# A change to a kernel

A Trainium2 kernel in raw Bass. Each change is traced through the code before it is run; then its result is given, and at the end why.

## The inputs

From the reference program:

~~~python
D_MODEL = 1024
BATCH = 1
SEQ = 1024
DEPTH = 1
DEC_BATCH = 1
DEC_SEQ = 64
PAST_LEN = 2048
CHUNK = 64
HEAD_DIM = 64
SWA_HEADS = 8
SWA_KV_HEADS = 2
SWA_GROUP = SWA_HEADS // SWA_KV_HEADS
WINDOW = 128
WIN_CHUNKS = WINDOW // CHUNK
BAND = (WIN_CHUNKS + 1) * CHUNK
FOX_HEADS = 8
FOX_BLOCK = 128
N_BUCKETS = 32
MAX_DISTANCE = 128
D_FF = -(-8 * D_MODEL // (3 * 256)) * 256
EPS = 1e-6
NEG = -1e30
SCALE = HEAD_DIM ** -0.5
FORGET_BIAS = 3.0
QA_W = SWA_HEADS * HEAD_DIM
KVA_W = SWA_KV_HEADS * HEAD_DIM
FOX_W = FOX_HEADS * HEAD_DIM
F_OFF = QA_W + 2 * KVA_W + 3 * FOX_W
N_IN = F_OFF + FOX_HEADS + 2 * D_MODEL
kernel_name = 'hybrid_swa_sink_fox_stream_step'
_drawn_inputs = setup_inputs
def setup_inputs(seed: int = 0) -> dict:
    key = jax.random.key(seed)
    ks = jax.random.split(key, 20)
    f32 = jnp.float32
    def nrm(k, shape, scale):
        return jax.random.normal(k, shape, f32) * scale
    x_prompt = nrm(ks[0], (BATCH, SEQ, D_MODEL), 1.0)
    x_sample = nrm(ks[1], (DEC_BATCH, DEC_SEQ, D_MODEL), 1.0)
    cache_swa_k = nrm(ks[2], (DEPTH, DEC_BATCH, WINDOW, SWA_KV_HEADS, HEAD_DIM), 1.0)
    cache_swa_v = nrm(ks[3], (DEPTH, DEC_BATCH, WINDOW, SWA_KV_HEADS, HEAD_DIM), 1.0)
    cache_fox_k = nrm(ks[4], (DEPTH, DEC_BATCH, PAST_LEN, FOX_HEADS, HEAD_DIM), 1.0)
    cache_fox_v = nrm(ks[5], (DEPTH, DEC_BATCH, PAST_LEN, FOX_HEADS, HEAD_DIM), 1.0)
    cache_fox_logf = jax.nn.log_sigmoid(FORGET_BIAS + nrm(ks[6], (DEPTH, DEC_BATCH, PAST_LEN, FOX_HEADS), 0.3))
    g_mix = 1.0 + nrm(ks[7], (DEPTH, D_MODEL), 0.02)
    w_in = nrm(ks[8], (DEPTH, D_MODEL, N_IN), D_MODEL ** -0.5)
    w_in = w_in.at[:, :, F_OFF:F_OFF + FOX_HEADS].multiply(0.1)
    b_in = nrm(ks[9], (DEPTH, N_IN), 0.02).at[:, F_OFF:F_OFF + FOX_HEADS].add(FORGET_BIAS)
    rel_bias = nrm(ks[10], (N_BUCKETS, SWA_HEADS), 0.1)
    sinks = nrm(ks[11], (DEPTH, SWA_HEADS), 0.5)
    w_oa = nrm(ks[12], (DEPTH, QA_W, D_MODEL), QA_W ** -0.5)
    w_ob = nrm(ks[13], (DEPTH, FOX_W, D_MODEL), FOX_W ** -0.5)
    w_out = nrm(ks[14], (DEPTH, D_MODEL, D_MODEL), D_MODEL ** -0.5)
    g_ffn = 1.0 + nrm(ks[15], (DEPTH, D_MODEL), 0.02)
    w_gu = nrm(ks[16], (DEPTH, D_MODEL, 2 * D_FF), D_MODEL ** -0.5)
    w_down = nrm(ks[17], (DEPTH, D_FF, D_MODEL), D_FF ** -0.5)
    g_final = 1.0 + nrm(ks[18], (D_MODEL,), 0.02)
    return {'x_prompt': x_prompt, 'x_sample': x_sample,
            'cache_swa_k': cache_swa_k, 'cache_swa_v': cache_swa_v,
            'cache_fox_k': cache_fox_k, 'cache_fox_v': cache_fox_v, 'cache_fox_logf': cache_fox_logf,
            'g_mix': g_mix, 'w_in': w_in, 'b_in': b_in, 'rel_bias': rel_bias, 'sinks': sinks,
            'w_oa': w_oa, 'w_ob': w_ob, 'w_out': w_out, 'g_ffn': g_ffn, 'w_gu': w_gu,
            'w_down': w_down, 'g_final': g_final}
def setup_inputs(seed=0):
    import zlib
    import numpy as np
    out = dict(_drawn_inputs(seed))
    spreads = {}
    factors = {'cache_fox_logf': 64.0,
     'g_mix': 2.847,
     'rel_bias': 8.0,
     'sinks': 64.0,
     'g_ffn': 3.899,
     'g_final': 8.402}
    for name, (base, spread) in spreads.items():
        noise = np.random.default_rng([zlib.crc32(name.encode()), seed]).standard_normal(out[name].shape)
        drawn = base * np.exp(spread * noise) if base else spread * noise
        out[name] = __import__('jax').numpy.asarray(drawn.astype(out[name].dtype))
    for name, factor in factors.items():
        out[name] = (out[name] * factor).astype(out[name].dtype)
    return out
~~~

## The kernel

This version passes the check below. Parts that the changes do not touch are left out, as marked.

~~~python
from contextlib import ExitStack
import concourse.bass as bass
from concourse import mybir
F32 = mybir.dt.float32
F32R = mybir.dt.float32r
ALU = mybir.AluOpType
ACT = mybir.ActivationFunctionType
AX_X = mybir.AxisListType.X
P = 128
D = 1024
KD = D // P
SEQ, DEC, PAST = 1024, 64, 2048
T = SEQ + DEC
NPT = SEQ // P
NT = NPT + 1
HD = 64
CHUNK, WINDOW = 64, 128
FF = 2816
NFF = FF // P
EPS = 1e-6
NEG = -1e30
LOWEST = -3e38
SCALE = HD ** -0.5
N_BUCKETS, MAX_DISTANCE = 32, 128
QA, KA, VA, QB, KB, VB = 0, 4, 5, 6, 10, 14
NZ = 18
F_OFF = NZ * P
GATE_A = F_OFF + 8
GATE_B = GATE_A + D
N_IN = GATE_B + D
THIRDS = [(0, 384), (384, 768), (768, T)]
GROUPS = [(0, 4, 0, 512, [(0, 512)]), (4, 5, 512, 576, [(0, 288), (288, 576)])]
REL = 384
BLOCKS = [(KA, KA * P), (VA, VA * P)]
# ... lines 35 to 40 left out
NB = len(BLOCKS)
B_QA, B_KB, B_VB, B_QB, B_GATE = 2, 6, 10, 14, 18
N_DENSE = 3 * NB
EARLY = 18
CH_G = [NB, NB + 82]
OFF_C, OFF_D, OFF_E, OFF_F = 0, 8, 16, 60
N_STREAM = 136
N_UNITS = 140
def rows_of(t):
    return P if t < NPT else DEC
def pair_start(p):
    return 18 * p if p < 4 else 72 + 16 * (p - 4)
def is_tok(n):
    return B_KB <= n < B_QB
def is_saved(n):
    return n >= 2 and not B_VB <= n < B_QB
def saves(n):
    return sum(is_saved(m) for m in range(2, n + 1) if m % 2 == n % 2)
def piece_at(step):
    if step == -1:
        return EARLY - 1
    return EARLY + step // 2 if 0 <= step < N_STREAM and step % 2 == 0 else None
def block_of(p):
    return (p % 2, p // 2) if p < 6 else (p // 3, p % 3)
def bank_of(p):
    return p % 4 if p < 8 else p % 2
def build_program(nc, x_prompt, x_sample, cache_swa_k, cache_swa_v, cache_fox_k, cache_fox_v, cache_fox_logf,
# ... lines 68 to 95 left out
    zg_d = nc.dram_tensor("zg_d", [NB, P, T], F32, kind="Internal").ap()
    ab_d = nc.dram_tensor("ab_d", [2, P, KD, T], F32, kind="Internal").ap()
    negc_d = nc.dram_tensor("negc_d", [8, T + PAST], F32, kind="Internal").ap()
    relrow_d = nc.dram_tensor("relrow_d", [8, REL], F32, kind="Internal").ap()
    with ExitStack() as ctx:
        base = (nc.sbuf_base + 63) // 64 * 64
        cursor = [base]
        def place(name, shape, dt=F32, at=None):
            n = 4
            for s in shape[1:]:
                n *= s
            off = cursor[0] if at is None else at
            if at is None:
                cursor[0] += (n + 31) // 32 * 32
            return nc.alloc_sbuf_tensor_at(name, shape, dt, offset=off)
# ... lines 111 to 131 left out
        SPROB, PROBT, OTOK, OTH, OTL, STG = H0 + 104448, H0 + 112896, H0 + 121600, H0 + 122624, H0 + 126976, H0 + 131328
# ... lines 133 to 203 left out
        ps = ctx.enter_context(nc.psum_tensor("ps", [P, 8, 512], F32))
        sems = {}
        def sem(name):
            if name not in sems:
                sems[name] = ctx.enter_context(nc.semaphore(name))
            return sems[name]
# ... lines 210 to 221 left out
        def v8(t, s):
            return t[:, s, :].rearrange("p (k n) -> p k n", k=8)
        def v2(t, s):
            return t[:, s, :].rearrange("p (k n) -> p k n", k=2)
# ... lines 226 to 278 left out
        def pieces_before(p):
            return units[pair_start(p + 1) - 1]["piece1"]
        def emptied(g):
            return sem(("pt_act", "pt_dve")[g % 2]), g // 2 + 1
# ... lines 283 to 312 left out
        def norm_bank(t, q):
            return 6 - 2 * (t % 2) + q
        def score_room(u):
            if u["kind"] == "new":
                return sprob[:, :, :].rearrange("p b c -> p (b c)")
            return sprob[0:u["rows"], u["n"] % 2, :]
        def turned_at(u):
            return 0 if u["kind"] == "new" else (u["n"] % 2) * T
# ... lines 321 to 341 left out
            def hold():
                sp.sem_inc(sem("sp_hold"), 1)
            def load_chunk(n, slot, parts):
                if not isinstance(n, int) or n >= 2:
                    sp.wait_ge(w_lo_done, n - 1)
                    hold()
                for dst, src in parts:
                    sp.dma_start(dst, src).then_inc(w_landed[slot], 16)
            def cols8(view, slot, c0):
                r = v8(w_raw, slot)
                return [(r[:, 4 * h:4 * h + 4, :], view[:, 4 * h:4 * h + 4, bass.ds(c0, P)]) for h in range(2)]
            def rows2(view, slot, k0, c0):
                r = v2(w_raw, slot)
                return [(r[:, h:h + 1, :], view[:, bass.ds(k0 + h, 1), c0:c0 + 512]) for h in range(2)]
            def cols_ab(slot, j):
                r = v8(w_raw, slot)
                return [(r[:, 0:4, :], w_oa_v[:, :, P * j:P * j + P]), (r[:, 4:8, :], w_ob_v[:, :, P * j:P * j + P])]
            def load_block(n):
                if n < NB:
                    load_chunk(n, n % 2, cols8(w_in_v, n % 2, BLOCKS[n][1]))
                else:
                    load_chunk(n, n % 2, cols_ab(n % 2, n - NB))
            def load_x(t):
                if t >= 4:
                    sp.wait_ge(sem("xn_ready"), t - 3)
                src = xp[t] if t < NPT else xs_d
                sp.dma_start(xa[0:rows_of(t), t % 4, :], src).then_inc(sem(f"xa_landed{t % 4}"), 16)
            def saved_block(n):
                sp.wait_ge(sem(f"zg_saved{n % 2}"), 16 * saves(n))
            def load_twice(dst, n, cols, name):
                for e in range(2):
                    for half in range(2):
                        sp.dma_start(dst[64 * half:64 * half + 64, e, 0:cols.stop - cols.start], zg_d[n, 64 * e:64 * e + 64, cols]) \
                            .then_inc(sem(name), 16)
# ... lines 376 to 400 left out
            def load_cache(i):
                if i == 0:
                    sp.wait_ge(s_ready, pieces_before(6))
                else:
                    sp.wait_ge(misc_ready, turn_index[("cache", i - 1, 3)] + 1)
                sp.dma_start(kc_raw[:, :, :], ck_fox[:, :, P * i:P * i + P]).then_inc(sem("kc_landed"), 16)
# ... lines 407 to 426 left out
            def load_values(i):
                if i < 2:
                    sp.wait_ge(s_ready, pieces_before(7))
                else:
                    sp.wait_ge(o_ready, N_STREAM + i - 1)
                sp.dma_start(vc[i % 2][:, :, :], cv_fox[:, :, P * i:P * i + P]).then_inc(sem(f"vc_landed{i % 2}"), 16)
                sp.dma_start(vk_tok[:, i % 2, :], sv_fox[:, P * i:P * i + P]).then_inc(sem(f"vc_landed{i % 2}"), 16)
            def load_ab(g, part):
                _, _, tok0, ntok, _ = GROUPS[g]
                dst = rooms[g][("ab_a", "ab_b")[part]]
                for x in range(2):
                    sp.dma_start(dst[:, x, :, :].bitcast(F32), ab_d[x, :, 4 * part:4 * part + 4, tok0:tok0 + ntok]) \
                        .then_inc(sem(f"ab_landed{g}{part}"), 16)
            def load_gates(g, j):
                _, _, tok0, ntok, slices = GROUPS[g]
                if j >= 2:
                    sp.wait_ge(sem(f"c{g}_gated"), 2 * len(slices) * (j - 1))
                if g == 0:
                    saved_block(B_GATE + 2 * j)
                    saved_block(B_GATE + 2 * j + 1)
                sp.dma_start(rooms[g][f"g_in{j % 2}"][:, :, :],
                             zg_d[B_GATE + 2 * j:B_GATE + 2 * j + 2, :, tok0:tok0 + ntok].rearrange("b p t -> p b t")) \
                    .then_inc(sem(f"g_landed{g}{j % 2}"), 16)
# ... lines 450 to 578 left out
            def save_block(n):
                pool.wait_ge(z_evac, 3 * n + 3)
                pool.dma_start(zg_d[n], stg[:, n % 2, :]).then_inc(sem(f"zg_saved{n % 2}"), 16)
            def store_tok(ev):
                _, n, part = ev
                i = (n - B_KB) % 4
                cols = slice(P * i, P * i + P)
                prompt, new = (pk_fox, sk_fox) if n < B_VB else (pv_fox, sv_fox)
                pool.wait_ge(misc_done, turn_index[ev] + 1)
                if part < 2:
                    tiles = slice(4 * part, 4 * part + 4)
                    pool.dma_start(prompt[:, tiles, cols], tokst[:, tiles, :]).then_inc(sem(f"tok_stored_{'ab'[part]}"), 16)
                else:
                    pool.dma_start(new[:, cols], tokst[0:DEC, NPT, :]).then_inc(sem("tok_stored_s"), 16)
            def save_outputs(n, half):
                u = units[n]
                k, cols = u["pair"], slice(512 * half, 512 if half == 0 else T if u["pair"] < 4 else SEQ)
                pool.wait_ge(misc_done, turn_index[("ot", n)] + 1)
                for x, src in enumerate((ot_hi, ot_lo)):
                    pool.dma_start(ab_d[x, :, k, cols], src[:, cols].bitcast(F32)).then_inc(sem(f"ab_saved{half}"), 16)
            def save_new(s):
                pool.wait_ge(misc_done, turn_index[("ots", s)] + 1)
                for x, src in enumerate((ots_hi, ots_lo)):
                    for h in range(2):
                        pool.dma_start(ab_d[x, HD * h:HD * h + HD, 4 + s, SEQ:T], src[:, s % 2, HD * h:HD * h + HD].bitcast(F32)) \
                            .then_inc(sem(f"abs_saved{s % 2}"), 16)
# ... lines 605 to 642 left out
        def _(a):
            def split_hi(n, slot):
                m = (n - slot) // 2 if isinstance(n, int) else None
                a.wait_ge(w_landed[slot], 32 * (m + 1) if m is not None else 16 * (n - slot) + 32)
                if not isinstance(n, int) or n > NB + 1:
                    a.wait_ge(w_used, n - 1 - NB)
                elif n >= 2:
                    a.wait_ge(z_pe, 3 * (n - 1) if n >= 4 else 3 + n)
                nc.scalar.copy(w_hi[:, slot, :], w_raw[:, slot, :]).then_inc(w_hi_done, 1)
            def norm_square(x_ap, junk, R, tag, t):
                nc.scalar.activation(junk, x_ap, ACT.Square, accum_out=stat[0:R, t % 8, 0:1]) \
                    .then_inc(sem("squared"), 1)
            def norm_sqrt(R, tag, t):
                a.wait_ge(sem("recip"), normed[tag] + t + 1)
                nc.scalar.activation(stat[0:R, t % 8, 3:4], stat[0:R, t % 8, 2:3], ACT.Sqrt).then_inc(sem("rstd"), 1)
            def norm_hi(dst, R, tag, t, c0):
                for q in range(2):
                    a.wait_ge(sem("turned"), 2 * (turned[tag] + t) + q + 1)
                    nc.scalar.copy(dst[:, 4 * q:4 * q + 4, c0:c0 + R],
                                   ps[:, norm_bank(t, q), :].rearrange("p (k c) -> p k c", k=4)[:, :, 0:R]) \
                        .then_inc(sem("turned_hi"), 1)
            def square_a(t):
                R = rows_of(t)
                a.wait_ge(sem(f"xa_landed{t % 4}"), 16 * (t // 4 + 1))
                if t >= 2:
                    a.wait_ge(sem("turned"), 2 * (t - 1))
                norm_square(xa[0:R, t % 4, :], xn[0:R, t % 2, :], R, "a", t)
            def evac(p):
                n, s = block_of(p)
                c0, c1 = THIRDS[s]
                if s == 0 and n >= 4:
                    if is_saved(n - 2):
                        a.wait_ge(sem(f"zg_saved{n % 2}"), 16 * saves(n - 2))
                    if is_tok(n - 2):
                        a.wait_ge(misc_done, turn_index[("tok", n - 2, 2)] + 1)
                a.wait_ge(z_pe, p + 1)
                out = zkv[:, n, c0:c1] if n < 2 else stg[:, n % 2, c0:c1]
                col = BLOCKS[n][0]
                nc.scalar.activation(out, ps[:, bank_of(p), 0:c1 - c0], ACT.Identity, bias=bin_cols[:, col:col + 1]) \
                    .then_inc(z_evac, 1)
                if s == 2:
                    split_hi(n + 2, n % 2)
            def exp(n):
                u = units[n]
                R, W = u["rows"], u["width"]
                c = slice(n % 4, n % 4 + 1)
                a.wait_ge(m_ready, n + 1)
                if u["kind"] == "swa":
                    nc.scalar.activation(sinkexp[0:R, c], u["first"], ACT.Exp, bias=negm[0:R, c])
                probs = score_room(u)[:, 0:W]
                nc.scalar.activation(probs, probs, ACT.Exp, bias=negm[0:R, c], accum_out=rowsum[0:R, c]).then_inc(p_ready, 1)
            def turned_hi(ev):
                if ev[0] == "tok":
                    return
                a.wait_ge(misc_ready, turn_index[ev] + 1)
                if ev[0] == "ot":
                    u = units[ev[1]]
                    R, t, p = u["rows"], u["t"], u["pair"]
                    if p and t in (0, 4):
                        a.wait_ge(sem(f"ab_saved{t // 4}"), 32 * p)
                    ins = nc.scalar.copy(ot_hi[:, P * t:P * t + R], ps[:, 7, 0:R])
                elif ev[0] == "cache":
                    _, i, c = ev
                    for e in range(2):
                        rows = slice(64 * e, 64 * e + 64)
                        ins = nc.scalar.copy(ks[i % 2][rows, e, 512 * c:512 * c + 512], ps[rows, 7, :])
                else:
                    i = ev[1]
                    if i >= 2:
                        a.wait_ge(sem(f"abs_saved{i % 2}"), 64 * (i // 2))
                    ins = nc.scalar.copy(ots_hi[:, i % 2, :], ps[0:HD, 7, 0:P])
                ins.then_inc(misc_hi_done, 1)
            def stage_hi(what):
                kind, p = what[:2]
                if kind == "new":
                    i = p
                    a.wait_ge(sem("new_landed"), 128 * (i + 1))
                    if i:
                        a.wait_ge(s_ready, units[N_STREAM + i - 1]["piece1"])
                    nc.scalar.copy(ks[i % 2][:, :, PAST:], ks_new[:, :, :]).then_inc(new_hi_done, 1)
                    nc.scalar.mul(qs_hi[:, :, :], qs_raw[:, :, :], SCALE).then_inc(new_hi_done, 1)
                    return
                e, s = what[2], p % 2
                if kind == "k":
                    a.wait_ge(sem(f"k_landed{s}"), 64 * ((p - 4) // 2 + 1))
                    nc.scalar.copy(k_stack[s][:, e, :], kz[s][:, e, 0:SEQ]).then_inc(k_hi_done, 1)
                else:
                    a.wait_ge(sem(f"q_landed{s}"), 64 * (p // 2 + 1))
                    w = T if p < 4 else SEQ
                    if p >= 4:
                        a.wait_ge(k_lo_done, 2 * (p - 4) + 2)
                    nc.scalar.mul(q_hi[s][:, e, 0:w], qz[s][:, e, 0:w], SCALE).then_inc(q_hi_done, 1)
            square_a(0)
            for t in range(NT):
                norm_sqrt(rows_of(t), "a", t)
                if t + 1 < NT:
                    square_a(t + 1)
                if t >= 1:
                    norm_hi(h_hi, rows_of(t - 1), "a", t - 1, P * (t - 1))
                if t == 2 or t == 3:
                    split_hi(t - 2, t - 2)
                if t == 4:
                    a.wait_ge(small_landed, 16 * 8)
                    a.wait_ge(sem("wf_zero"), 1)
                    nc.scalar.copy(wf_s[:, :, 0:8], wf_raw[:, :, :]).then_inc(sem("wf_split"), 1)
                    a.wait_ge(sem("bin_ready"), 1)
                if t >= 6:
                    evac(t - 6)
            norm_hi(h_hi, rows_of(NT - 1), "a", NT - 1, P * (NT - 1))
            evac(3)
            a.wait_ge(consts_made, 3)
            nc.scalar.copy(ident_r[:, :], ident[:, :]).then_inc(sem("consts_act"), 1)
            nc.scalar.copy(causal_r[:, :], causal[:, :]).then_inc(sem("consts_act"), 1)
            for e in range(2):
                rows = slice(64 * e, 64 * e + 64)
                nc.scalar.copy(causal_s[rows, :], causal[rows, rows]).then_inc(sem("consts_act"), 1)
            evac(4)
            evac(5)
            a.wait_ge(sem("lf_step"), 1)
            nc.scalar.activation(expo[:, :], expo[:, :], ACT.Exp).then_inc(sem("lf_exp"), 1)
            a.wait_ge(sem("lf_step"), 2)
            nc.scalar.activation(logp[:, :], onep[:, :], ACT.Ln).then_inc(sem("lf_ln"), 1)
            a.wait_ge(z_evac, 6)
            for kv in range(2):
                rows = slice(64 * kv, 64 * kv + 64)
                nc.scalar.copy(ka_stack[rows, kv, 0:SEQ], zkv[rows, 0, 0:SEQ]).then_inc(sem("s_k_hi"), 1)
                nc.scalar.copy(ka_stack[rows, kv, SEQ + WINDOW:], zkv[rows, 0, SEQ:T]).then_inc(sem("s_k_hi"), 1)
            for p in range(6, 9):
                evac(p)
            a.wait_ge(sem("s_prep_pe"), 4)
            for kv in range(2):
                rows = slice(64 * kv, 64 * kv + 64)
                nc.scalar.copy(ka_stack[rows, kv, SEQ:SEQ + WINDOW], ps[rows, 7, 0:P]).then_inc(sem("s_k_hi"), 1)
            for p in range(9, 12):
                evac(p)
            stage_hi(("q", 0, 0))
            evac(12)
            stage_hi(("q", 0, 1))
            evac(13)
            evac(14)
            evac(15)
            exp(0)
            evac(16)
            for n in range(N_STREAM):
                if n + 1 < N_STREAM:
                    exp(n + 1)
                p = piece_at(n - 1)
                if p is not None:
                    evac(p)
                empty_groups(a, nc.scalar.copy, 0, units[n])
                for ev in turns_at[n]:
                    turned_hi(ev)
                for what in splits_at[n]:
                    stage_hi(what)
            exp(N_STREAM)
            evac(86)
            turned_hi(("ot", N_STREAM - 1))
            for s in range(4):
                d = 87 + 4 * s
                empty_groups(a, nc.scalar.copy, 0, units[N_STREAM + s])
                if s < 3:
                    turned_hi(("cache", s + 1, 0))
                evac(d)
                if s < 3:
                    turned_hi(("cache", s + 1, 1))
                    turned_hi(("cache", s + 1, 2))
                evac(d + 1)
                if s < 3:
                    turned_hi(("cache", s + 1, 3))
                turned_hi(("ots", s))
                if s < 3:
                    stage_hi(("new", s + 1))
                evac(d + 2)
                if s < 3:
                    exp(N_STREAM + s + 1)
                    evac(d + 3)
            for g, (t0, nt, tok0, ntok, slices) in enumerate(GROUPS):
                b = CH_G[g]
                r = rooms[g]
                x1, silu, act, as_hi, h2_hi = r["x1"], r["silu"], r["act"], r["as_hi"], r["h2_hi"]
                def gates(j):
                    a.wait_ge(sem(f"g_landed{g}{j % 2}"), 16 * (j // 2 + 1))
                    g_in = r[f"g_in{j % 2}"]
                    nc.scalar.activation(g_in[:, :, :], g_in[:, :, :], ACT.Sigmoid).then_inc(sem(f"gate{g}"), 1)
                def merged_hi(j):
                    a.wait_ge(sem(f"c{g}_sum"), j + 1)
                    nc.scalar.copy(r["mg_hi"][:, j, 0:ntok], r["tmp_b"][:, 0:ntok]).then_inc(sem(f"c{g}_hi"), 1)
                gates(0)
                for j in range(KD):
                    if g or j:
                        split_hi(b + j + 1, (j + 1) % 2)
                    if j:
                        merged_hi(j - 1)
                    if g == 1 and j < 2:
                        final_norm(range(0, 2) if j == 0 else range(2, GROUPS[0][1]))
                    if j + 1 < KD:
                        gates(j + 1)
                merged_hi(KD - 1)
                for half in range(2):
                    with a.Fori(0, 2) as i:
                        for q in range(2):
                            split_hi(b + OFF_D + 4 * half + 2 * i + q + 1, (q + 1) % 2)
                tag = f"d{g}"
                def square_d(t):
                    R = rows_of(t0 + t)
                    a.wait_ge(sem(f"{tag}_x1"), nt + t + 1)
                    if t >= 2:
                        a.wait_ge(sem("turned"), 2 * (turned[tag] + t - 1))
                    norm_square(x1[0:R, t, :], yn[0:R, t % 2, :], R, tag, t)
                if g == 1:
                    for parity in range(2):
                        a.wait_ge(sem(f"y_stored0{parity}"), 16 * ((GROUPS[0][1] + 1 - parity) // 2))
                square_d(0)
# ... lines 856 to 862 left out
                def e_block(f, n, par, first):
                    split_hi(n + 1, 1)
                    split_hi(n + 2, 0)
                    if not first:
                        a.wait_ge(sem(f"e{g}_act"), len(slices) * (f - 1))
                    for s, (c0, c1) in enumerate(slices):
                        nc.scalar.activation(silu[:, par, c0:c1], ps[:, 4 * par + s, 0:c1 - c0], ACT.Silu) \
                            .then_inc(sem(f"e{g}_silu"), 1)
# ... lines 871 to 875 left out
                def act_hi(m, kt, par, first):
                    if not first:
                        a.wait_ge(w_used, b + OFF_F + m - 1 - NB)
                    src = act[:, bass.ds(kt, 2), 0:ntok] if not isinstance(kt, int) else act[:, kt:kt + 2, 0:ntok]
                    nc.scalar.copy(as_hi[:, par, :, 0:ntok], src).then_inc(sem(f"f{g}_ahi"), 1)
# ... lines 881 to 893 left out
                def final_norm(tiles, g=g, t0=t0, nt=nt, x1=x1):
                    tag = f"y{g}"
                    def square_y(t):
                        R = rows_of(t0 + t)
                        a.wait_ge(sem(f"f{g}_evac"), nt + t + 1)
                        if t >= 2:
                            a.wait_ge(sem(f"y_stored{g}{t % 2}"), 16 * (t // 2))
                        norm_square(x1[0:R, t, :], yn[0:R, t % 2, :], R, tag, t)
# ... lines 902 to 910 left out
        def _(v):
            def split_lo(n, slot):
                v.wait_ge(w_hi_done, n + 1)
                nc.vector.tensor_tensor(w_lo[:, slot, :], w_raw[:, slot, :], w_hi[:, slot, :].bitcast(F32), ALU.subtract) \
                    .then_inc(w_lo_done, 1)
            def norm_recip(R, tag, t):
                s = stat[0:R, t % 8, :]
                v.wait_ge(sem("squared"), normed[tag] + t + 1)
                nc.vector.tensor_scalar(s[:, 1:2], s[:, 0:1], 1.0 / D, EPS, ALU.mult, ALU.add).then_inc(sem("mean"), 1)
                v.wait_ge(sem("mean"), normed[tag] + t + 1)
                nc.vector.reciprocal(s[:, 2:3], s[:, 1:2]).then_inc(sem("recip"), 1)
            def norm_scale(dst, x_ap, g_row, R, tag, t):
                v.wait_ge(sem("rstd"), normed[tag] + t + 1)
                nc.vector.scalar_tensor_tensor(out=dst, in0=x_ap, scalar=stat[0:R, t % 8, 3:4], in1=g_row[0:R, :],
                                               op0=ALU.mult, op1=ALU.mult).then_inc(sem("xn_ready" if tag[0] != "y" else "y_ready"), 1)
            def norm_lo(dst_lo, dst_hi, R, tag, t, c0):
                for q in range(2):
                    v.wait_ge(sem("turned_hi"), 2 * (turned[tag] + t) + q + 1)
                    nc.vector.tensor_tensor(dst_lo[:, 4 * q:4 * q + 4, c0:c0 + R],
                                            ps[:, norm_bank(t, q), :].rearrange("p (k c) -> p k c", k=4)[:, :, 0:R],
                                            dst_hi[:, 4 * q:4 * q + 4, c0:c0 + R].bitcast(F32), ALU.subtract) \
                        .then_inc(sem("turned_lo"), 1)
            def stack_lo(stack, src, e, cols, src_cols):
                hi, lo = slice(64 * e, 64 * e + 64), slice(64 - 64 * e, 128 - 64 * e)
                return nc.vector.tensor_tensor(stack[lo, e, cols], src(hi, src_cols), stack[hi, e, cols].bitcast(F32), ALU.subtract)
            def scaled_rest(out, x, hi):
                return nc.vector.scalar_tensor_tensor(out=out, in0=x, scalar=SCALE, in1=hi.bitcast(F32), op0=ALU.mult,
                                                      op1=ALU.subtract)
            def scores(n):
                u = units[n]
                R = u["rows"]
# ... lines 942 to 961 left out
            def chained(ins):
                chain[0] += 1
                ins.then_inc(sem("o_self"), 1)
                v.wait_ge(sem("o_self"), chain[0])
# ... lines 966 to 978 left out
                                                      None, ALU.mult)
                else:
                    ins = nc.vector.tensor_scalar(o_tok[0:R, tl, HD * e:HD * e + HD], ps[0:R, 6, 0:HD], rinv[0:R, c], None,
                                                  ALU.mult)
                ins.then_inc(o_evac, 1)
            def turned_lo(ev):
                if ev[0] == "tok":
                    _, n, part = ev
                    v.wait_ge(misc_ready, turn_index[ev] + 1)
                    if n > B_KB:
                        v.wait_ge(sem(f"tok_stored_{'abs'[part]}"), 16 * (n - B_KB))
                    if part < 2:
                        ins = nc.vector.tensor_copy(tokst[:, 4 * part:4 * part + 4, :], ps[:, 7, :].rearrange("p (t c) -> p t c", t=4))
                    else:
                        ins = nc.vector.tensor_copy(tokst[0:DEC, NPT, :], ps[0:DEC, 7, 0:P])
                    ins.then_inc(misc_done, 1)
                    return
                v.wait_ge(misc_hi_done, hi_index[ev] + 1)
                if ev[0] == "ot":
                    u = units[ev[1]]
                    R, t, p = u["rows"], u["t"], u["pair"]
                    if p and t in (0, 4):
                        v.wait_ge(sem(f"ab_saved{t // 4}"), 32 * p)
                    cols = slice(P * t, P * t + R)
                    ins = nc.vector.tensor_tensor(ot_lo[:, cols], ps[:, 7, 0:R], ot_hi[:, cols].bitcast(F32), ALU.subtract)
                elif ev[0] == "cache":
                    _, i, c = ev
                    for e in range(2):
                        ins = stack_lo(ks[i % 2], lambda rows, cc: ps[rows, 7, cc], e, slice(512 * c, 512 * c + 512), slice(0, 512))
                else:
                    i = ev[1]
                    ins = nc.vector.tensor_tensor(ots_lo[:, i % 2, :], ps[0:HD, 7, 0:P], ots_hi[:, i % 2, :].bitcast(F32), ALU.subtract)
                ins.then_inc(misc_done, 1)
            def stage_lo(what):
                kind, p = what[:2]
                upper = slice(64, 128)
                if kind == "new":
                    i = p
                    v.wait_ge(new_hi_done, 2 * i + 1)
                    nc.vector.tensor_tensor(ks[i % 2][upper, :, PAST:], ks_new[upper, :, :], ks[i % 2][upper, :, PAST:].bitcast(F32),
                                            ALU.subtract).then_inc(new_lo_done, 1)
                    v.wait_ge(new_hi_done, 2 * i + 2)
                    scaled_rest(qs_lo[:, :, :], qs_raw[:, :, :], qs_hi[:, :, :]).then_inc(new_lo_done, 1)
                    return
                e, s = what[2], p % 2
                if kind == "k":
                    v.wait_ge(k_hi_done, 2 * (p - 4) + e + 1)
                    nc.vector.tensor_tensor(k_stack[s][upper, e, :], kz[s][upper, e, 0:SEQ], k_stack[s][upper, e, :].bitcast(F32),
                                            ALU.subtract).then_inc(k_lo_done, 1)
                else:
                    v.wait_ge(q_hi_done, 2 * p + e + 1)
                    w = T if p < 4 else SEQ
                    scaled_rest(q_lo[s][:, e, 0:w], qz[s][:, e, 0:w], q_hi[s][:, e, 0:w]).then_inc(q_lo_done, 1)
            nc.vector.memset(one[:, :], 1.0).then_inc(sem("dve_fill"), 1)
            nc.vector.memset(wf_s[:, :, :].bitcast(F32), 0.0).then_inc(sem("wf_zero"), 1)
            norm_recip(P, "a", 0)
            v.wait_ge(gmix_landed, 16)
            for t in range(NT):
                R = rows_of(t)
                norm_scale(xn[0:R, t % 2, :], xa[0:R, t % 4, :], gmix_row, R, "a", t)
                if t + 1 < NT:
                    norm_recip(rows_of(t + 1), "a", t + 1)
                if t >= 1:
                    norm_lo(h_lo, h_hi, rows_of(t - 1), "a", t - 1, P * (t - 1))
                if t == 2 or t == 3:
                    split_lo(t - 2, t - 2)
                if t == 2:
                    v.wait_ge(sem("setup_pe"), 2)
                    nc.vector.tensor_copy(relrow[:, :], ps[0:8, 0, 0:REL]).then_inc(sem("relrow_ready"), 1)
                    nc.vector.tensor_copy(bin_cols[:, :], ps[:, 1, 0:34]).then_inc(sem("bin_ready"), 1)
                if t == 4:
                    v.wait_ge(sem("wf_split"), 1)
                    nc.vector.tensor_tensor(wf_s[:, :, 32:40], wf_raw[:, :, :], wf_s[:, :, 0:8].bitcast(F32), ALU.subtract) \
                        .then_inc(sem("wf_split"), 1)
            norm_lo(h_lo, h_hi, rows_of(NT - 1), "a", NT - 1, P * (NT - 1))
            for s, (c0, c1) in enumerate(THIRDS):
                v.wait_ge(sem("f_pe"), s + 1)
                nc.vector.tensor_copy(logp[:, c0:c1], ps[32:40, 4 + s, 0:c1 - c0]).then_inc(sem("f_part"), 1)
                v.wait_ge(sem("f_part"), s + 1)
                nc.vector.scalar_tensor_tensor(out=logit[:, c0:c1], in0=ps[0:8, 4 + s, 0:c1 - c0], scalar=bf_col[:, :],
                                               in1=logp[:, c0:c1], op0=ALU.add, op1=ALU.add).then_inc(sem("f_evac"), 1)
            v.wait_ge(sem("f_evac"), 3)
            nc.vector.scalar_tensor_tensor(out=expo[:, :], in0=logit[:, :], scalar=-1.0, in1=logit[:, :],
                                           op0=ALU.mult, op1=ALU.min).then_inc(sem("lf_step"), 1)
            v.wait_ge(sem("lf_exp"), 1)
            nc.vector.tensor_scalar(onep[:, :], expo[:, :], 1.0, None, ALU.add).then_inc(sem("lf_step"), 1)
            v.wait_ge(sem("lf_step"), 2)
            nc.vector.scalar_tensor_tensor(out=expo[:, :], in0=onep[:, :], scalar=1.0, in1=expo[:, :],
                                           op0=ALU.subtract, op1=ALU.subtract).then_inc(sem("lf_step"), 1)
            v.wait_ge(sem("lf_step"), 3)
            v.wait_ge(sem("lf_ln"), 1)
            nc.vector.tensor_tensor(logp[:, :], logp[:, :], expo[:, :], ALU.subtract).then_inc(sem("lf_step"), 1)
            v.wait_ge(sem("lf_step"), 4)
            nc.vector.scalar_tensor_tensor(out=lf_row[:, :], in0=logit[:, :], scalar=0.0, in1=logp[:, :],
                                           op0=ALU.min, op1=ALU.subtract).then_inc(sem("lf_ready"), 1)
            split_lo(2, 0)
            split_lo(3, 1)
            for n in range(4):
                v.wait_ge(sem("clf_pe"), n + 1)
                nc.vector.tensor_scalar(neglf[:, SEQ + 512 * n:SEQ + 512 * n + 512], ps[0:8, 4 + n, :], -1.0, None, ALU.mult) \
                    .then_inc(sem("neglf_made"), 1)
            v.wait_ge(sem("lf_ready"), 1)
            nc.vector.tensor_scalar(neglf[:, 0:SEQ], lf_row[:, 0:SEQ], -1.0, None, ALU.mult).then_inc(sem("neglf_made"), 1)
            nc.vector.tensor_scalar(neglf[:, SEQ + PAST:], lf_row[:, SEQ:T], -1.0, None, ALU.mult).then_inc(sem("neglf_made"), 1)
            v.wait_ge(sem("neglf_made"), 6)
            v.wait_ge(sem("dve_fill"), 1)
            for c0, c1 in ((0, SEQ), (SEQ, SEQ + PAST + DEC)):
                nc.vector.tensor_tensor_scan(neglf[:, c0:c1], one[0:8, :].broadcast_to([8, c1 - c0]), neglf[:, c0:c1],
                                             0.0, ALU.mult, ALU.add).then_inc(sem("scan"), 1)
            v.wait_ge(sem("scan"), 2)
            nc.vector.tensor_copy(rinv[0:8, 0:1], neglf[:, SEQ + PAST + DEC - 1:]).then_inc(sem("negc_ready"), 1)
            v.wait_ge(sem("negc_ready"), 1)
            nc.vector.tensor_scalar(neglf[:, SEQ:], neglf[:, SEQ:], rinv[0:8, 0:1], None, ALU.subtract) \
                .then_inc(sem("negc_ready"), 1)
            v.wait_ge(sem("lf_tok_pe"), 1)
            nc.vector.tensor_copy(lf_tok[:, 0:NPT * 8], ps[:, 4, 0:NPT * 8])
            nc.vector.tensor_copy(lf_tok[0:DEC, NPT * 8:], ps[0:DEC, 4, NPT * 8:NT * 8]).then_inc(sem("lf_tok_ready"), 1)
            for q in range(4):
                v.wait_ge(sem("bias_pe"), q + 1)
                nc.vector.tensor_copy(bias[:, 2 * q:2 * q + 2, :],
                                      ps[:, 5 + q % 3, :].rearrange("p (h j) -> p h j", h=2)).then_inc(sem("bias_evac"), 1)
            v.wait_ge(sem("bias_evac"), 4)
            nc.vector.memset(bias[0:CHUNK, :, WINDOW + CHUNK:256], NEG).then_inc(sem("bias_evac"), 1)
            nc.vector.memset(bias[CHUNK:P, :, 0:CHUNK], NEG).then_inc(sem("bias_evac"), 1)
            for kv in range(2):
                for n, (cols, src) in enumerate(((slice(0, SEQ), slice(0, SEQ)), (slice(SEQ + WINDOW, T + WINDOW), slice(SEQ, T)))):
                    v.wait_ge(sem("s_k_hi"), 2 * kv + n + 1)
                    stack_lo(ka_stack, lambda rows, cc: zkv[rows, 0, cc], kv, cols, src).then_inc(sem("s_k_lo"), 1)
            split_lo(4, 0)
            for q in range(2):
                v.wait_ge(sem("s_prep_pe"), q + 1)
                nc.vector.tensor_copy(va_tok[:, 4 * q:4 * q + 4, :], ps[:, 4 + q, :].rearrange("p (t c) -> p t c", t=4)) \
                    .then_inc(sem("s_prep_evac"), 1)
            v.wait_ge(sem("s_prep_pe"), 3)
            nc.vector.tensor_copy(va_tok[0:DEC, NPT + 1, :], ps[0:DEC, 6, 0:P])
            nc.vector.tensor_copy(ka_out[0:DEC, 1, :], ps[0:DEC, 6, P:2 * P])
            nc.vector.tensor_copy(ka_out[:, 0, :], ps[:, 6, 2 * P:3 * P]).then_inc(sem("s_prep_evac"), 1)
            for kv in range(2):
                v.wait_ge(sem("s_k_hi"), 5 + kv)
                stack_lo(ka_stack, lambda rows, cc: ps[rows, 7, cc], kv, slice(SEQ, SEQ + WINDOW), slice(0, P)) \
                    .then_inc(sem("s_k_lo"), 1)
            split_lo(5, 1)
            stage_lo(("q", 0, 0))
            stage_lo(("q", 0, 1))
            split_lo(6, 0)
            v.wait_ge(sem("bias_evac"), 6)
            v.wait_ge(sem("kv_stored"), 16 * 8)
            scores(0)
            scores(1)
            for n in range(N_STREAM):
                empty_groups(v, nc.vector.tensor_copy, 1, units[n])
                if n + 2 < N_STREAM:
                    scores(n + 2)
                for ev in turns_at[n]:
                    turned_lo(ev)
                for what in splits_at[n]:
                    stage_lo(what)
                p = piece_at(n - 1)
                if p is not None and p % 3 == 2:
                    split_lo(p // 3 + 2, p // 3 % 2)
                if n >= 1:
                    normalise(n - 1)
                if n == pair_start(7) + 1:
                    v.wait_ge(o_ready, pair_start(7))
                    nc.vector.memset(qs_raw[:, :, :], 0.0).then_inc(sem("qs_zero"), 1)
            normalise(N_STREAM - 1)
            scores(N_STREAM)
            split_lo(30, 0)
            turned_lo(("ot", N_STREAM - 1))
            for s in range(4):
                d = 87 + 4 * s
                empty_groups(v, nc.vector.tensor_copy, 1, units[N_STREAM + s])
                if s < 3:
                    turned_lo(("cache", s + 1, 0))
                if d % 3 == 2:
                    split_lo(d // 3 + 2, d // 3 % 2)
                if s < 3:
                    turned_lo(("cache", s + 1, 1))
                normalise(N_STREAM + s)
                if s < 3:
                    turned_lo(("cache", s + 1, 2))
                if (d + 1) % 3 == 2:
                    split_lo((d + 1) // 3 + 2, (d + 1) // 3 % 2)
                if s < 3:
                    turned_lo(("cache", s + 1, 3))
# ... lines 1164 to 1166 left out
                if (d + 2) % 3 == 2:
                    split_lo((d + 2) // 3 + 2, (d + 2) // 3 % 2)
                if s < 3:
                    scores(N_STREAM + s + 1)
                    if (d + 3) % 3 == 2:
                        split_lo((d + 3) // 3 + 2, (d + 3) // 3 % 2)
            for g, (t0, nt, tok0, ntok, slices) in enumerate(GROUPS):
                b = CH_G[g]
# ... lines 1175 to 1178 left out
                def times_gate(out, j, which):
                    for s, (c0, c1) in enumerate(slices):
                        nc.vector.tensor_tensor(out[:, c0:c1], ps[:, 4 * (j % 2) + 2 * which + s, 0:c1 - c0],
                                                r[f"g_in{j % 2}"][:, which, c0:c1], ALU.mult).then_inc(sem(f"c{g}_gated"), 1)
                def merged_lo(j):
                    v.wait_ge(sem(f"c{g}_hi"), j + 1)
                    nc.vector.tensor_tensor(r["mg_lo"][:, j, 0:ntok], tmp_b[:, 0:ntok], r["mg_hi"][:, j, 0:ntok].bitcast(F32),
                                            ALU.subtract).then_inc(sem(f"c{g}_lo"), 1)
                for j in range(KD):
                    if g or j:
                        split_lo(b + j + 1, (j + 1) % 2)
                    if j:
                        merged_lo(j - 1)
# ... lines 1192 to 1205 left out
                def residual(half, done, name):
                    v.wait_ge(w_used, done - NB)
                    for t in range(nt):
                        R = rows_of(t0 + t)
                        part = x1[0:R, t, 512 * half:512 * half + 512]
                        nc.vector.tensor_tensor(part, ps[0:R, (half * nt + t) % 6, :], part, ALU.add).then_inc(sem(name), 1)
                merged_lo(KD - 1)
                for q in range(3):
                    split_lo(b + OFF_D + q + 1, (q + 1) % 2)
                split_lo(b + OFF_D + 4, 0)
                split_lo(b + OFF_D + 5, 1)
                v.wait_ge(sem(f"x1_landed{g}"), 16 * nt)
                residual(0, b + OFF_D + 4, f"d{g}_x1")
                for q in range(5, 8):
                    split_lo(b + OFF_D + q + 1, (q + 1) % 2)
                residual(1, b + OFF_D + 8, f"d{g}_x1")
                tag = f"d{g}"
                norm_recip(rows_of(t0), tag, 0)
                v.wait_ge(sem("grow_landed"), 32)
                for t in range(nt):
                    R = rows_of(t0 + t)
# ... lines 1227 to 1232 left out
                def finish_ff(f, n, par):
                    v.wait_ge(w_used, n + 2 - NB)
                    v.wait_ge(sem(f"e{g}_silu"), ns * (f + 1))
                    for s, (c0, c1) in enumerate(slices):
                        dst = act[:, bass.ds(f, 1), c0:c1]
                        nc.vector.tensor_tensor(dst, ps[:, 4 * par + 2 + s, 0:c1 - c0], silu[:, par, c0:c1], ALU.mult) \
                            .then_inc(sem(f"e{g}_act"), 1)
                split_lo(b + OFF_E + 1, 1)
                split_lo(b + OFF_E + 2, 0)
                split_lo(b + OFF_E + 3, 1)
                finish_ff(0, b + OFF_E, 0)
                split_lo(b + OFF_E + 4, 0)
                with v.Fori(1, NFF // 2) as i:
                    n = b + OFF_E + 4 * i
                    split_lo(n + 1, 1)
                    finish_ff(2 * i - 1, n - 2, 1)
                    split_lo(n + 2, 0)
                    split_lo(n + 3, 1)
                    finish_ff(2 * i, n, 0)
                    split_lo(n + 4, 0)
                finish_ff(NFF - 1, b + OFF_F - 2, 1)
                def act_lo(m, kt, par):
                    v.wait_ge(sem(f"f{g}_ahi"), m + 1)
                    nc.vector.tensor_tensor(as_lo[:, par, :, 0:ntok], act[:, bass.ds(kt, 2), 0:ntok],
                                            as_hi[:, par, :, 0:ntok].bitcast(F32), ALU.subtract).then_inc(sem(f"f{g}_alo"), 1)
                v.wait_ge(sem(f"e{g}_act"), ns * NFF)
                act_lo(0, 0, 0)
                for half in range(2):
                    n0 = b + OFF_F + 11 * half
                    with v.Fori(0, 5) as i:
                        for q in range(2):
                            split_lo(n0 + 2 * i + q + 1, (half + q + 1) % 2)
                            act_lo(11 * half + 2 * i + q + 1, 4 * i + 2 * q + 2, (half + q + 1) % 2)
                    if not (g == 1 and half == 1):
                        split_lo(n0 + 11, (half + 1) % 2)
                    if half == 0:
                        act_lo(11, 0, 1)
                    residual(half, n0 + 11, f"f{g}_evac")
                def final_norm(tiles, g=g, t0=t0, nt=nt, x1=x1):
                    tag = f"y{g}"
                    for t in tiles:
                        if t == 0:
                            norm_recip(rows_of(t0), tag, 0)
                        R = rows_of(t0 + t)
                        norm_scale(yn[0:R, t % 2, :], x1[0:R, t, :], gfin_row, R, tag, t)
                        if t + 1 < nt:
                            norm_recip(rows_of(t0 + t + 1), tag, t + 1)
# ... lines 1280 to 1282 left out
        def _(pe):
            def split_product(out, l_hi, l_lo, r_hi, r_lo, start, stop):
                nc.tensor.matmul(out, l_hi, r_hi, start=start, stop=False)
                nc.tensor.matmul(out, l_hi, r_lo, start=False, stop=False)
                return nc.tensor.matmul(out, l_lo, r_hi, start=False, stop=stop)
            def t_block(slot, kts, bank0, slices, x_hi, x_lo):
                hi, lo = v8(w_hi, slot), v8(w_lo, slot)
                for s, (c0, c1) in enumerate(slices):
                    for k in kts:
                        last = split_product(ps[:, bank0 + s, 0:c1 - c0], hi[:, k, :], lo[:, k, :], x_hi(k)[:, c0:c1],
                                             x_lo(k)[:, c0:c1], k == kts[0], k == kts[-1])
                return last
            def turn_tile(src, R, t, tag):
                pe.wait_ge(sem("xn_ready"), turned[tag] + t + 1)
                for q in range(2):
                    if t >= 2:
                        pe.wait_ge(sem("turned_lo"), 2 * (turned[tag] + t - 2) + q + 1)
                    for k in range(4):
                        last = nc.tensor.transpose(ps[:, norm_bank(t, q), P * k:P * k + R], src[:, P * (4 * q + k):P * (4 * q + k) + P],
                                                   ident[0:R, 0:R])
                    last.then_inc(sem("turned"), 1)
# ... lines 1304 to 1316 left out
            def scores(n):
                u = units[n]
                R = u["rows"]
# ... lines 1320 to 1341 left out
            def turn(n):
# ... lines 1343 to 1345 left out
                for g in range(u["group0"], u["group1"]):
# ... lines 1347 to 1349 left out
                    for blk in range(b0, min(b0 + 4, nb)):
                        K = u["v"][blk].shape[0]
# ... lines 1352 to 1354 left out
            def outputs(n):
# ... lines 1356 to 1370 left out
                for blk, val in enumerate(u["v"]):
                    K = val.shape[0]
# ... lines 1373 to 1375 left out
            def turn_one(ev):
# ... lines 1377 to 1379 left out
                if ev[0] == "ot":
                    u = units[ev[1]]
                    R = u["rows"]
# ... lines 1383 to 1403 left out
            def logits(s):
                c0, c1 = THIRDS[s]
                pe.wait_ge(sem("turned_lo"), 2 * (NT if s == 2 else NPT))
                for k in range(KD):
                    for x, h in enumerate((h_hi, h_lo)):
                        last = nc.tensor.matmul(ps[:, 4 + s, 0:c1 - c0], wf_s[:, k, :], h[:, k, c0:c1], start=k == 0 and x == 0,
                                                stop=k == KD - 1 and x == 1)
                last.then_inc(sem("f_pe"), 1)
            def turn_x(t):
                turn_tile(xn[0:rows_of(t), t % 2, :], rows_of(t), t, "a")
# ... lines 1414 to 1447 left out
            for t in range(NT):
                R = rows_of(t)
# ... lines 1450 to 1513 left out
            for g, (t0, nt, tok0, ntok, slices) in enumerate(GROUPS):
# ... lines 1515 to 1534 left out
                def token_products(slot, half, first, last_k, l_hi, l_lo, k_of):
                    hi, lo = v2(w_hi, slot), v2(w_lo, slot)
                    for q in range(2):
                        for t in range(nt):
                            R = rows_of(t0 + t)
                            lh = l_hi(k_of + q)[:, P * t:P * t + R]
                            ll = l_lo(k_of + q)[:, P * t:P * t + R]
                            last = split_product(ps[0:R, (half * nt + t) % 6, :], lh, ll, hi[:, q, :], lo[:, q, :],
                                                 first and q == 0, last_k and q == 1)
                    return last
# ... lines 1545 to 1557 left out
                def e_block(f, n, par, first):
                    pe.wait_ge(w_lo_done, n + 1)
                    if not first:
                        pe.wait_ge(sem(f"e{g}_act"), ns * (f - 1))
                    t_block(0, range(KD), 4 * par, slices, lambda k: h2_hi[:, k, :], lambda k: h2_lo[:, k, :]).then_inc(w_used, 1)
                    pe.wait_ge(w_lo_done, n + 2)
                    t_block(1, range(KD), 4 * par + 2, slices, lambda k: h2_hi[:, k, :], lambda k: h2_lo[:, k, :]).then_inc(w_used, 1)
# ... lines 1565 to 1572 left out
                    def f_chunk(n, m, slot, first, last_k):
                        pe.wait_ge(w_lo_done, n + 1)
                        pe.wait_ge(sem(f"f{g}_alo"), m + 1)
                        token_products(slot, half, first, last_k, lambda k: as_hi[:, slot, k, :], lambda k: as_lo[:, slot, k, :], 0) \
                            .then_inc(w_used, 1)
# ... lines 1578 to 1585 left out
_INS = ['x_prompt', 'x_sample', 'cache_swa_k', 'cache_swa_v', 'cache_fox_k', 'cache_fox_v', 'cache_fox_logf',
        'g_mix', 'w_in', 'b_in', 'rel_bias', 'sinks', 'w_oa', 'w_ob', 'w_out', 'g_ffn', 'w_gu', 'w_down', 'g_final']
_OUTS = [(1, 1024, 1024), (1, 64, 1024), (1, 1, 128, 2, 64), (1, 1, 128, 2, 64), (1, 1, 1024, 8, 64), (1, 1, 1024, 8, 64),
         (1, 1, 1024, 8), (1, 1, 128, 2, 64), (1, 1, 128, 2, 64), (1, 1, 64, 8, 64), (1, 1, 64, 8, 64), (1, 1, 64, 8)]
def bucket_onehot():
    import numpy as np
    rel = np.arange(REL) - 255
    n = np.abs(rel)
    large = 8 + sum((n * n >= 64 * 2 ** k).astype(int) for k in range(1, 8))
    bucket = np.where(rel > 0, N_BUCKETS // 2, 0) + np.where(n < 8, n, large)
    return (np.arange(N_BUCKETS)[:, None] == bucket[None, :]).astype(np.float32)
def kernel(**inputs):
# ... lines 1598 to 1603 left out
    for name in _INS:
        a = _np.ascontiguousarray(inputs[name])
        arrays[f"in_{name}_dram"] = a
        args.append(nc.dram_tensor(f"in_{name}_dram", a.shape, _mybir.dt.from_np(a.dtype), kind="ExternalInput").ap())
    arrays["in_onehot_dram"] = bucket_onehot()
    args.append(nc.dram_tensor("in_onehot_dram", (N_BUCKETS, REL), _mybir.dt.float32, kind="ExternalInput").ap())
    for i, shape in enumerate(_OUTS):
        args.append(nc.dram_tensor(f"out_{i}_dram", shape, _mybir.dt.float32, kind="ExternalOutput").ap())
# ... lines 1612 to 1615 left out
~~~

## The check

Each version is built for the chip and then run in the instruction-level simulator with its race detector on. The run must end, and the outputs must be finite and agree with the reference within bounds. A version can fail by a data race, a semaphore race, a deadlock, NaN or inf, wrong values, a read of memory that it has not written, or a refusal by the build. The simulator fills memory that was never written with NaN and refuses most reads of bytes that still belong to an earlier tile.

## Change 1, to the kernel above

~~~diff
--- before.py
+++ after.py
@@ -760,6 +760,7 @@
             evac(5)
             a.wait_ge(sem("lf_step"), 1)
             nc.scalar.activation(expo[:, :], expo[:, :], ACT.Exp).then_inc(sem("lf_exp"), 1)
+            evac(6)
             a.wait_ge(sem("lf_step"), 2)
             nc.scalar.activation(logp[:, :], onep[:, :], ACT.Ln).then_inc(sem("lf_ln"), 1)
             a.wait_ge(z_evac, 6)
@@ -767,8 +768,8 @@
                 rows = slice(64 * kv, 64 * kv + 64)
                 nc.scalar.copy(ka_stack[rows, kv, 0:SEQ], zkv[rows, 0, 0:SEQ]).then_inc(sem("s_k_hi"), 1)
                 nc.scalar.copy(ka_stack[rows, kv, SEQ + WINDOW:], zkv[rows, 0, SEQ:T]).then_inc(sem("s_k_hi"), 1)
-            for p in range(6, 9):
-                evac(p)
+            evac(7)
+            evac(8)
             a.wait_ge(sem("s_prep_pe"), 4)
             for kv in range(2):
                 rows = slice(64 * kv, 64 * kv + 64)
~~~

### Trace

1. The hunks.
   - Hunk 1 adds `evac(6)` on ScalarE between the `Exp` that increments `lf_exp` and `a.wait_ge(sem("lf_step"), 2)`. It touches `z_pe`, `z_evac`, one PSUM bank and `stg`.
   - Hunk 2 replaces `for p in range(6, 9)` by `evac(7)` and `evac(8)`. Pieces 6, 7 and 8 are still evacuated once each, in ascending order.

2. Operands of the moved call. For p = 6, `block_of` gives (6 // 3, 6 % 3) = (2, 0), so n = 2, s = 0, columns 0:384. `bank_of(6)` = 6 % 4 = 2. The output is `stg[:, 0, 0:384]`, since n is not below 2. The guard `if s == 0 and n >= 4` is false, so no saved-block wait is due. `s == 2` is false, so no `split_hi` follows. The instruction is an `ACT.Identity` from PSUM to SBUF in fp32, which ScalarE may do. `bin_cols` is covered by the earlier `a.wait_ge(sem("bin_ready"), 1)`. Operands close cleanly.

3. Does `a.wait_ge(z_evac, 6)` still cover `zkv`? After the change seven increments precede it in ScalarE program order. They all come from one engine whose queue the Trainium skill describes as strict FIFO, and the first six are pieces 0 to 5. The `zkv` pieces are blocks 0 and 1, which are exactly pieces 0 to 5. This order is not where the change bites.

4. The moved call brings a wait with it: `a.wait_ge(z_pe, p + 1)`, that is `z_pe >= 7`. What must happen before the seventh increment? Pieces 0 to 5 are the three thirds of blocks 0 and 1; piece 6 is the first third of block 2. Its weights are chunk 2 in slot 0. The body of `dense` is left out, so its wait lines are not quoted here. The product itself uses both weight halves, as `t_block` shows: `hi, lo = v8(w_hi, slot), v8(w_lo, slot)`. The low half of chunk 2 is written by `split_lo(2, 0)` on VectorE.

5. High half of chunk 2: is it available? `split_hi(n + 2, n % 2)` runs in `evac` when s is 2. `evac(4)` is block (0, 2), giving `split_hi(2, 0)`; it waits for `z_pe >= 3 + 2 = 5`. `evac(5)` gives `split_hi(3, 1)`, which waits for 6. Both stand before the moved call, so this half is supplied.

6. Low half of chunk 2: where is `split_lo(2, 0)` in VectorE's program? VectorE runs `split_lo(0, 0)` and `split_lo(1, 1)` in the tile loop at t = 2 and t = 3, so `w_lo_done` reaches 2. Then come the logit evacuations and the log-sigmoid chain:
   - `expo` is made, `lf_step` = 1;
   - `v.wait_ge(sem("lf_exp"), 1)`, then `onep`, `lf_step` = 2;
   - `expo` again, `lf_step` = 3;
   - `v.wait_ge(sem("lf_step"), 3)`, then `v.wait_ge(sem("lf_ln"), 1)`;
   - two more operations, ending with `lf_ready`;
   - only then `split_lo(2, 0)` and `split_lo(3, 1)`.

   So `split_lo(2, 0)` sits behind the wait on `lf_ln`.

7. Who increments `lf_ln`? Only `nc.scalar.activation(logp[:, :], onep[:, :], ACT.Ln).then_inc(sem("lf_ln"), 1)`, which now stands after `evac(6)` in ScalarE's stream. With real values:
   - ScalarE has done `Exp` and waits at `z_pe >= 7`;
   - TensorE has finished pieces 0 to 5, `z_pe` = 6, and piece 6 needs `w_lo` of chunk 2, hence `w_lo_done >= 3`;
   - VectorE holds `w_lo_done` = 2 and waits at `lf_ln >= 1`;
   - `lf_ln` is 0, because `Ln` is behind ScalarE's wait.

   That is a cycle of three engines. In the earlier order `Ln` was issued first, VectorE passed, `split_lo(2, 0)` ran, and `evac(6)` could be met.

8. Could the seventh `z_pe` come from elsewhere? `evac` takes pieces in the order of p, and `split_hi` counts `z_pe` as `3 * (n - 1)` for later chunks: three per block, consistent with one increment per piece. TensorE running piece 6 without waiting for the low half would read `w_lo` slot 0 still holding chunk 0, which the unchanged kernel could not survive since its VectorE split is equally late. The cycle stands.

9. Hunk 2 alone: `evac(8)` is block 2, s = 2, and it still issues `split_hi(4, 0)` before the `s_prep_pe` wait, as earlier. Nothing further is found there.

10. Weighing: the operand and counting questions close. The cycle through `z_pe`, `w_lo_done` and `lf_ln` does not depend on timing and is met on every schedule. The residual doubt is only the unseen wait inside `dense`. The forecast is that the run stops with ScalarE, VectorE and TensorE waiting on one another.

Verdict before the run: it deadlocks (chance of passing: 3 in 100).

### Result

The version deadlocked.

~~~text
DeadlockException: Deadlock detected!
simulate(): machine quiescent with 24 timeline(s) still parked — deadlock:
  core 0 I-1019: parked on SemWait { wait: SyncWait { sync_type: semaphore, id: 179, ant_name: Some("negc_ready"), wait_mode: sem_ge_imm, wait_value: Some(2), wait_reg: None }, receive_overhead_ns: 8 }
  core 0 I-1333: parked on SemWait { wait: SyncWait { sync_type: semaphore, id: 105, ant_name: Some("z_pe"), wait_mode: sem_ge_imm, wait_value: Some(7), wait_reg: None }, receive_overhead_ns: 8 }
  core 0 I-192: parked on SemWait { wait: SyncWait { sync_type: semaphore, id: 103, ant_name: Some("w_lo_done"), wait_mode: sem_ge_imm, wait_value: Some(3), wait_reg: None }, receive_overhead_ns: 0 }
  core 0 I-3414: parked on SemWait { wait: SyncWait { sync_type: semaphore, id: 194, ant_name: Some("lf_ln"), wait_mode: sem_ge_imm, wait_value: Some(1), wait_reg: None }, receive_overhead_ns: 7 }
[cut]
~~~

## Trying a fix

Steps 6 and 7 of the trace found this: `I-1333` holds `z_pe` at 7, `I-192` holds `w_lo_done` at 3, and `I-3414` holds `lf_ln` at 1. The added `evac(6)` ahead of `Ln` closes the cycle. With VectorE's order left alone, `Ln` must be issued first; moving only that call supplies it.

~~~diff
--- before.py
+++ after.py
@@ -761,7 +761,7 @@
             a.wait_ge(sem("lf_step"), 1)
             nc.scalar.activation(expo[:, :], expo[:, :], ACT.Exp).then_inc(sem("lf_exp"), 1)
-            evac(6)
             a.wait_ge(sem("lf_step"), 2)
             nc.scalar.activation(logp[:, :], onep[:, :], ACT.Ln).then_inc(sem("lf_ln"), 1)
+            evac(6)
             a.wait_ge(z_evac, 6)
             for kv in range(2):
~~~

`Ln` frees VectorE for `lf_ready` and `split_lo(2, 0)`, so piece 6 can run while ScalarE waits in `evac(6)`. Piece 6 is still evacuated before the `ka_stack` copies, as the change wanted. The write to `stg` stays behind the log-sigmoid chain, as in the passing kernel. The remaining risk is a left-out TensorE wait that needs `s_k_hi` before piece 6; the stop at `w_lo_done` 3 makes that unlikely. The seventh `z_evac` follows the six counted ones. Chance of passing: 91 in 100.

The patched version passed the check.

The run confirms that the ring is gone once `Ln` precedes `evac(6)`; the patched version was not run on a chip. It is a cure with no added wait. It gives up only the place between `Exp` and `Ln`. Moving VectorE's `split_lo(2, 0)` before its `lf_ln` wait may be another mend; it rests on the left-out TensorE lines. The try put `w_lo_done` 3 in the ring, but `sp.wait_ge(w_lo_done, n - 1)` gives 3 for chunk 4 too, so that line need not be TensorE's.

## Why change 1 failed

The rule is from the code: a wait holds back everything behind it on its engine, so an increment that another engine needs to meet that wait must not stand behind it. Before the change `Ln` stood ahead of `evac(6)`, and VectorE could go on to its split. The Trainium skill's page on debugging hangs lists an unsatisfiable set of waits as a cause, so a chip would hang too (not run).

The trace in hindsight. The forecast was right. Steps 6 and 7 decided it, and they hold. The recounts hold as well: `split_hi(2, 0)` waits for 3 + 2 = 5, `split_hi(3, 1)` for 6, and VectorE has made 2 of the `w_lo_done` increments. The open doubt was the left-out wait in `dense`, which steps 4 and 8 inferred from the weight halves. The patched version bears out that the seventh `z_pe` depends on `Ln`, since only the order of those two calls was changed; it does not show the left-out wait itself.

To carry over. When a call that carries its own wait is moved ahead of a semaphore increment on one engine, follow that wait back through the other engines and check that none of them needs the postponed increment to supply it.
